# Finer-grained statistics for the last two tiles of the closing layer norm, and a rebalanced sample-row multiply

A Trainium2 kernel in raw Bass, reviewed for correctness before it was run.

## The reference

~~~python
import math
import jax, jax.numpy as jnp
from jax import lax
import numpy as np
D_MODEL = 1024
BATCH = 1
SEQ = 512
DEPTH = 1
DEC_BATCH = 8
DEC_SEQ = 4
PAST_LEN = 256
PAGE_SIZE = 128
HEAD_DIM = 64
H_A = 6
H_B = 6
C_GROUPS = 4
C_GROUP_DIM = 64
W_A = H_A * HEAD_DIM
W_B = H_B * HEAD_DIM
W_C = C_GROUPS * C_GROUP_DIM
MIX_WIDTH = W_A + W_B + W_C
IN_WIDTH = 3 * W_A + 3 * W_B + 2 * W_C
MOBA_BLOCK = 256
MOBA_TOPK = 3
MOBA_QBLOCK = 64
SB_QBLOCK = 128
CHUNK = 128
D_FF = 4 * D_MODEL
DEEPNORM_ALPHA = (2 * DEPTH) ** 0.25
DEEPNORM_BETA = (8 * DEPTH) ** -0.25
LN_EPS = 1e-5
kernel_name = 'hymba_moba_stickbreak_gmlp_deepnorm_step'
def layer_norm(x, g, b):
    xf = x.astype(jnp.float32)
    mu = xf.mean(-1, keepdims=True)
    var = jnp.square(xf - mu).mean(-1, keepdims=True)
    return ((xf - mu) * lax.rsqrt(var + LN_EPS) * g + b).astype(x.dtype)
def alibi_slopes(n):
    def pow2(m):
        start = 2.0 ** (-8.0 / m)
        return [start ** (i + 1) for i in range(m)]
    p = 2 ** int(math.floor(math.log2(n)))
    s = pow2(p)
    if p < n:
        s = s + pow2(2 * p)[0::2][: n - p]
    return jnp.asarray(np.array(s, dtype=np.float32))
def moba_attention(q, k, v, q_pos, slopes, q_block):
    Bn, H, Q, D = q.shape
    L = k.shape[2]
    n_blk = -(-L // MOBA_BLOCK)
    pad = n_blk * MOBA_BLOCK - L
    k = jnp.pad(k, ((0, 0), (0, 0), (0, pad), (0, 0)))
    v = jnp.pad(v, ((0, 0), (0, 0), (0, pad), (0, 0)))
    kb = k.reshape(Bn, H, n_blk, MOBA_BLOCK, D)
    vb = v.reshape(Bn, H, n_blk, MOBA_BLOCK, D)
    k_mean = kb.astype(jnp.float32).mean(3)
    k_sel = min(MOBA_TOPK, n_blk)
    scale = HEAD_DIM ** -0.5
    blk_ids = jnp.arange(n_blk)
    offs = jnp.arange(MOBA_BLOCK)
    bi = jnp.arange(Bn)[:, None, None]
    hi = jnp.arange(H)[None, :, None]
    def attend(args):
        qc, pc = args
        qb = pc.shape[0]
        cur = pc // MOBA_BLOCK
        gate = jnp.einsum('bhqd,bhnd->bhqn', qc.astype(jnp.float32), k_mean)
        gate = jnp.where(blk_ids[None, :] < cur[:, None], gate, -jnp.inf)
        _, top = lax.top_k(gate, k_sel)
        sel_ok = top < cur[:, None]
        cur_b = jnp.broadcast_to(cur[:, None], (Bn, H, qb, 1))
        blocks = jnp.concatenate([top, cur_b], -1)
        ok = jnp.concatenate([sel_ok, jnp.ones(cur_b.shape, bool)], -1)
        ns = blocks.shape[-1]
        flat = blocks.reshape(Bn, H, qb * ns)
        kg = kb[bi, hi, flat].reshape(Bn, H, qb, ns, MOBA_BLOCK, D)
        vg = vb[bi, hi, flat].reshape(Bn, H, qb, ns, MOBA_BLOCK, D)
        kpos = blocks[..., None] * MOBA_BLOCK + offs
        s = jnp.einsum('bhqd,bhqnsd->bhqns', qc, kg).astype(jnp.float32) * scale
        dist = (pc[:, None, None] - kpos).astype(jnp.float32)
        s = s - slopes[:, None, None, None] * dist
        mask = ok[..., None] & (kpos <= pc[:, None, None])
        s = jnp.where(mask, s, -jnp.inf)
        p = jax.nn.softmax(s.reshape(Bn, H, qb, ns * MOBA_BLOCK), axis=-1)
        p = p.reshape(Bn, H, qb, ns, MOBA_BLOCK).astype(v.dtype)
        return jnp.einsum('bhqns,bhqnsd->bhqd', p, vg)
    nq = Q // q_block
    qs = q.reshape(Bn, H, nq, q_block, D).transpose(2, 0, 1, 3, 4)
    ps = q_pos.reshape(nq, q_block)
    out = lax.map(attend, (qs, ps))
    return out.transpose(1, 2, 0, 3, 4).reshape(Bn, H, Q, D)
def stick_breaking_attention(q, k, v, q_pos, q_block):
    Bn, H, Q, D = q.shape
    L = k.shape[2]
    kpos = jnp.arange(L)
    scale = HEAD_DIM ** -0.5
    def attend(args):
        qc, pc = args
        z = jnp.einsum('bhqd,bhld->bhql', qc, k).astype(jnp.float32) * scale
        before = kpos[None, :] < pc[:, None]
        log_keep = jnp.where(before, jax.nn.log_sigmoid(-z), 0.0)
        after = lax.cumsum(log_keep, axis=3, reverse=True) - log_keep
        a = jnp.where(before, jnp.exp(jax.nn.log_sigmoid(z) + after), 0.0)
        return jnp.einsum('bhql,bhld->bhqd', a.astype(v.dtype), v)
    nq = Q // q_block
    qs = q.reshape(Bn, H, nq, q_block, D).transpose(2, 0, 1, 3, 4)
    ps = q_pos.reshape(nq, q_block)
    out = lax.map(attend, (qs, ps))
    return out.transpose(1, 2, 0, 3, 4).reshape(Bn, H, Q, D)
def chunk_spatial_gating(u, v, w_s, b_s):
    Bn, T, G, gd = v.shape
    n = min(T, CHUNK)
    w = jnp.tril(w_s[:, :n, :n])
    vc = v.reshape(Bn, T // n, n, G, gd)
    mix = jnp.einsum('gts,bcsgd->bctgd', w, vc) + jnp.transpose(b_s[:, :n])[:, :, None]
    return u * mix.reshape(Bn, T, G, gd)
def gather_pages(cache_l, page_table):
    g = cache_l[page_table]
    return g.reshape(g.shape[0], g.shape[1] * g.shape[2], g.shape[3], g.shape[4])
def hybrid_layer(h, past, q_pos, moba_qb, sb_qb, slopes, w_in, w_out, w_s, b_s,
                 lnc_g, lnc_b, ln1_g, ln1_b, w_ff1, w_ff2, ln2_g, ln2_b):
    Bn, T, _ = h.shape
    z = h @ w_in
    sizes = (W_A, W_A, W_A, W_B, W_B, W_B, W_C, W_C)
    splits = [sum(sizes[: i + 1]) for i in range(len(sizes) - 1)]
    qa, ka, va, qb, kb, vb, uc, vc = jnp.split(z, splits, axis=-1)
    qa = qa.reshape(Bn, T, H_A, HEAD_DIM)
    ka = ka.reshape(Bn, T, H_A, HEAD_DIM)
    va = va.reshape(Bn, T, H_A, HEAD_DIM)
    qb = qb.reshape(Bn, T, H_B, HEAD_DIM)
    kb = kb.reshape(Bn, T, H_B, HEAD_DIM)
    vb = vb.reshape(Bn, T, H_B, HEAD_DIM)
    if past is None:
        fka, fva, fkb, fvb = ka, va, kb, vb
    else:
        pka, pva, pkb, pvb = past
        fka = jnp.concatenate([pka, ka], axis=1)
        fva = jnp.concatenate([pva, va], axis=1)
        fkb = jnp.concatenate([pkb, kb], axis=1)
        fvb = jnp.concatenate([pvb, vb], axis=1)
    bhld = lambda t: t.transpose(0, 2, 1, 3)
    o_a = moba_attention(bhld(qa), bhld(fka), bhld(fva), q_pos, slopes, moba_qb)
    o_b = stick_breaking_attention(bhld(qb), bhld(fkb), bhld(fvb), q_pos, sb_qb)
    uc = jax.nn.gelu(uc).reshape(Bn, T, C_GROUPS, C_GROUP_DIM)
    vc = layer_norm(jax.nn.gelu(vc).reshape(Bn, T, C_GROUPS, C_GROUP_DIM), lnc_g, lnc_b)
    o_c = chunk_spatial_gating(uc, vc, w_s, b_s)
    mixed = jnp.concatenate([
        o_a.transpose(0, 2, 1, 3).reshape(Bn, T, W_A),
        o_b.transpose(0, 2, 1, 3).reshape(Bn, T, W_B),
        o_c.reshape(Bn, T, W_C)], axis=-1)
    h = layer_norm(DEEPNORM_ALPHA * h + mixed @ w_out, ln1_g, ln1_b)
    f = jnp.square(jax.nn.relu(h @ w_ff1)) @ w_ff2
    h = layer_norm(DEEPNORM_ALPHA * h + f, ln2_g, ln2_b)
    return h, (ka, va, kb, vb, vc.reshape(Bn, T, W_C))
def setup_inputs(seed: int = 0) -> dict:
    key = jax.random.key(seed)
    ks = jax.random.split(key, 24)
    n_pages = PAST_LEN // PAGE_SIZE
    n_used = DEC_BATCH * n_pages
    n_pool = n_used + n_used // 4
    f32 = jnp.float32
    nrm = lambda k, shape, s: jax.random.normal(k, shape, f32) * s
    cshape = (DEPTH, n_pool, PAGE_SIZE, H_A, HEAD_DIM)
    cshape_b = (DEPTH, n_pool, PAGE_SIZE, H_B, HEAD_DIM)
    page_table = jax.random.permutation(ks[6], n_pool)[:n_used].astype(jnp.int32).reshape(DEC_BATCH, n_pages)
    w_in = nrm(ks[7], (DEPTH, D_MODEL, IN_WIDTH), D_MODEL ** -0.5)
    col = jnp.arange(IN_WIDTH)
    is_value = ((col >= 2 * W_A) & (col < 3 * W_A)) | ((col >= 3 * W_A + 2 * W_B) & (col < 3 * W_A + 3 * W_B))
    w_in = w_in * jnp.where(is_value, DEEPNORM_BETA, 1.0).astype(f32)
    return {
        'x_prompt': nrm(ks[0], (BATCH, SEQ, D_MODEL), 1.0),
        'x_sample': nrm(ks[1], (DEC_BATCH, DEC_SEQ, D_MODEL), 1.0),
        'cache_k_a': nrm(ks[2], cshape, 1.0),
        'cache_v_a': nrm(ks[3], cshape, 1.0),
        'cache_k_b': nrm(ks[4], cshape_b, 1.0),
        'cache_v_b': nrm(ks[5], cshape_b, 1.0),
        'page_table': page_table,
        'ln_in_g': 1.0 + nrm(ks[8], (D_MODEL,), 0.02),
        'ln_in_b': nrm(ks[9], (D_MODEL,), 0.02),
        'w_in': w_in,
        'w_out': nrm(ks[10], (DEPTH, MIX_WIDTH, D_MODEL), MIX_WIDTH ** -0.5 * DEEPNORM_BETA),
        'w_spatial': nrm(ks[11], (DEPTH, C_GROUPS, CHUNK, CHUNK), CHUNK ** -0.5),
        'b_spatial': 1.0 + nrm(ks[12], (DEPTH, C_GROUPS, CHUNK), 0.1),
        'ln_c_g': 1.0 + nrm(ks[13], (DEPTH, C_GROUPS, C_GROUP_DIM), 0.02),
        'ln_c_b': nrm(ks[14], (DEPTH, C_GROUPS, C_GROUP_DIM), 0.02),
        'ln1_g': 1.0 + nrm(ks[15], (DEPTH, D_MODEL), 0.02),
        'ln1_b': nrm(ks[16], (DEPTH, D_MODEL), 0.02),
        'w_ff1': nrm(ks[17], (DEPTH, D_MODEL, D_FF), D_MODEL ** -0.5 * DEEPNORM_BETA),
        'w_ff2': nrm(ks[18], (DEPTH, D_FF, D_MODEL), D_FF ** -0.5 * DEEPNORM_BETA),
        'ln2_g': 1.0 + nrm(ks[19], (DEPTH, D_MODEL), 0.02),
        'ln2_b': nrm(ks[20], (DEPTH, D_MODEL), 0.02),
    }
def reference(x_prompt, x_sample, cache_k_a, cache_v_a, cache_k_b, cache_v_b, page_table,
              ln_in_g, ln_in_b, w_in, w_out, w_spatial, b_spatial, ln_c_g, ln_c_b,
              ln1_g, ln1_b, w_ff1, w_ff2, ln2_g, ln2_b):
    slopes = alibi_slopes(H_A)
    hp = layer_norm(x_prompt, ln_in_g, ln_in_b)
    hs = layer_norm(x_sample, ln_in_g, ln_in_b)
    pos_p = jnp.arange(SEQ, dtype=jnp.int32)
    pos_s = PAST_LEN + jnp.arange(DEC_SEQ, dtype=jnp.int32)
    st_p = []
    st_s = []
    for l in range(DEPTH):
        params = (w_in[l], w_out[l], w_spatial[l], b_spatial[l], ln_c_g[l], ln_c_b[l],
                  ln1_g[l], ln1_b[l], w_ff1[l], w_ff2[l], ln2_g[l], ln2_b[l])
        hp, sp = hybrid_layer(hp, None, pos_p, min(MOBA_QBLOCK, SEQ), min(SB_QBLOCK, SEQ), slopes, *params)
        past = (gather_pages(cache_k_a[l], page_table), gather_pages(cache_v_a[l], page_table),
                gather_pages(cache_k_b[l], page_table), gather_pages(cache_v_b[l], page_table))
        hs, ss = hybrid_layer(hs, past, pos_s, 1, DEC_SEQ, slopes, *params)
        st_p.append(sp)
        st_s.append(ss)
    k_a_prompt = jnp.stack([s[0] for s in st_p])
    v_a_prompt = jnp.stack([s[1] for s in st_p])
    k_b_prompt = jnp.stack([s[2] for s in st_p])
    v_b_prompt = jnp.stack([s[3] for s in st_p])
    k_a_sample = jnp.stack([s[0] for s in st_s])
    v_a_sample = jnp.stack([s[1] for s in st_s])
    k_b_sample = jnp.stack([s[2] for s in st_s])
    v_b_sample = jnp.stack([s[3] for s in st_s])
    v_c_sample = jnp.stack([s[4] for s in st_s])
    return (hp, hs, k_a_prompt, v_a_prompt, k_b_prompt, v_b_prompt,
            k_a_sample, v_a_sample, k_b_sample, v_b_sample, v_c_sample)
_drawn_inputs = setup_inputs
def setup_inputs(seed=0):
    import zlib
    import numpy as np
    out = dict(_drawn_inputs(seed))
    spreads = {}
    factors = {'b_spatial': 2.86,
     'ln_c_b': 2.917,
     'ln1_g': 7.824,
     'ln1_b': 7.8,
     'ln2_g': 8.055,
     'ln2_b': 8.361}
    for name, (base, spread) in spreads.items():
        noise = np.random.default_rng([zlib.crc32(name.encode()), seed]).standard_normal(out[name].shape)
        drawn = base * np.exp(spread * noise) if base else spread * noise
        out[name] = __import__('jax').numpy.asarray(drawn.astype(out[name].dtype))
    for name, factor in factors.items():
        out[name] = (out[name] * factor).astype(out[name].dtype)
    return out
~~~

## The kernel before

This version passed the check below.

Parts that the change does not touch are left out, as marked.

~~~python
from contextlib import ExitStack
import numpy as np
from concourse import mybir
ALU = mybir.AluOpType
ACT = mybir.ActivationFunctionType
AX_X = mybir.AxisListType.X
F32 = mybir.dt.float32
F32R = mybir.dt.float32r
I32 = mybir.dt.int32
P = 128
D_MODEL = 1024
KT = D_MODEL // P
SEQ = 512
NB = 8
NQ = 4
NS = NB * NQ
T = SEQ + NS
QT = SEQ // P
CUT = NS + 2 * P
WIDE = (T - CUT, CUT)
SAMPLES, PROMPT = slice(0, NS), slice(NS, T)
HD = 64
H = 6
PAIRS = H // 2
W_ATT = H * HD
GROUPS = 4
W_C = GROUPS * HD
PAST = 256
PAGE = 128
PAGES = PAST // PAGE
CHUNK = 128
D_FF = 4 * D_MODEL
SCALE = HD ** -0.5
ALPHA = 2 ** 0.25
EPS = 1e-5
MOBA_BLOCK = 256
MOBA_TOPK = 3
assert max(SEQ, PAST + NQ) <= 2 * MOBA_BLOCK and MOBA_TOPK >= 2
SLOPES = [0.25, 0.0625, 0.015625, 0.00390625, 0.5, 0.125]
NEG = -1e30
SK = PAST + NS
IN_UNITS = 22
OUT_UNITS = D_MODEL // P
FG = 4
NG = D_FF // (P * FG)
FF_UNITS = 2 * NG * FG
UNITS = IN_UNITS + OUT_UNITS + FF_UNITS
STAGE = 2
RING = 4
ITEMS = 2 * PAIRS * QT * 2
STRASSEN = 2
ROUNDS = NG - STRASSEN
PRODUCTS = 7
PART = KT * P // 2
PARTS = 2 * PRODUCTS + 2 * FG
W_AT = (8, 9, 10, 4, 5, 6, 7, 0, 1, 2, 3)
EVEN = T // 2
UP_BANKS = 6
K_RING = 8
K_EARLY = 2
K_SLOT = (*range(8), 2, 3, 4, 5, 6, 7, 2, 3)
V_IN_KEYS = {(1, 2): 0, (1, 3): 1, (3, 0): 0, (3, 1): 1, (3, 2): 4, (3, 3): 5}
X_ORDER = (QT, *range(QT))
C_TILE = (2, 3, 0, 1)
Y_ORDER = (0, 1, QT, 2, 3)
def tile_cols(t):
    return SAMPLES if t == QT else slice(NS + P * t, NS + P * (t + 1))
def _pack(*sizes):
    at, out = 0, {}
# ... lines 70 to 73 left out
CONST, CONSTS = _pack(("ident", P), ("below_neg", P), ("upto", P), ("mean", P))
S_CONST, S_CONSTS = _pack(("s_bias", 2 * SK), ("s_neg", 2 * SK), ("s_head", W_ATT),
                          ("s_pick", 16), ("s_chunk", NS))
S_ROWS = 4 * SK
def hybrid_layer(nc, x_prompt, x_sample, weights, cache_k_a, cache_v_a, cache_k_b, cache_v_b,
# ... lines 79 to 88 left out
    kv_sample = [[o.rearrange("l b t h d -> (l b t) (h d)") for o in kv]
                 for kv in ((k_a_sample, v_a_sample), (k_b_sample, v_b_sample))]
    rows = [P] * QT + [NS]
    with ExitStack() as ctx:
        def sb(name, shape, dt=F32, to=None):
            return (to or ctx).enter_context(nc.sbuf_tensor(name, shape, dt))
        def sem(name):
            return ctx.enter_context(nc.semaphore(name))
# ... lines 97 to 136 left out
        z_c = sb("z_c", [P, 4, T], to=after_x)
        k_new = [sb(f"k_new{y}", [P, PAIRS, NS], to=after_x) for y in range(2)]
        kv_new = [sb(f"kv_new{y}", [NS, 2, W_ATT], to=after_x) for y in range(2)]
        pr = ExitStack()
        k_tok1 = sb("k_tok1", [P, QT, P], to=pr)
# ... lines 142 to 166 left out
        v_s = sb("v_s", [P, 4, (QT + 1) * GROUPS], to=sa)
        wbd = sb("wbd", [NS, GROUPS, NS], to=sa)
        lnc_col = sb("lnc_col", [P, 2], to=sa)
        bsp = sb("bsp", [P, 2, CHUNK], to=sa)
# ... lines 171 to 179 left out
        after_x.close()
        ff = ExitStack()
        sd_c = sb("sd_c", [P, 2, 3], to=ff)
        rstd_c = sb("rstd_c", [P, 2, 3], to=ff)
        rstd_d = sb("rstd_d", [P, 2, 3, P], to=ff)
        norm1 = ExitStack()
        sq = sb("sq", [P, KT, CUT], to=norm1)
        r_sum = sb("r_sum", [P, T], to=norm1)
        sq_sum = sb("sq_sum", [P, T], to=norm1)
        norm1.close()
        t_sum0 = sb("t_sum0", [P, KT // 2, EVEN], to=ff)
        after_t = sb("after_t", [P, P], to=ff)
        w_raw2 = sb("w_raw2", [P, STAGE, KT * P], to=ff)
        head = ExitStack()
        relu = sb("relu", [P, FG, T], to=head)
        head.close()
        kept = sb("kept", [P, 2, 4, EVEN], to=ff)
        hid = sb("hid", [P, 2, T], to=ff)
        up = ExitStack()
        t_hi = sb("t_hi", [P, 3, KT // 2, EVEN], F32R, to=up)
        t_lo = sb("t_lo", [P, 3, KT // 2, EVEN], F32R, to=up)
        t_late = ExitStack()
        t_sum1 = sb("t_sum1", [P, KT // 2, EVEN], to=t_late)
        t_sum2 = sb("t_sum2", [P, KT // 2, EVEN], to=t_late)
        t_late.close()
        s_sum = sb("s_sum", [P, 4, PART], to=up)
        after_s = sb("after_s", [P, P], to=up)
        up.close()
        wo = ExitStack()
        wo_hi = sb("wo_hi", [P, OUT_UNITS - RING, KT * P], F32R, to=wo)
        wo_lo = sb("wo_lo", [P, OUT_UNITS - RING, KT * P], F32R, to=wo)
        wo.close()
        ln2 = sb("ln2", [P, 2, D_MODEL], to=ff)
        gb = sb("gb", [2, D_MODEL], to=ff)
        y_pair = sb("y_pair", [P, 2], to=ff)
        y_rows = sb("y_rows", [2, P], to=ff)
        y_n = sb("y_n", [P, QT + 1, D_MODEL], to=ff)
        y_st = sb("y_st", [P, QT + 1, 12], to=ff)
        y_mv = sb("y_mv", [P, QT + 1, 2], to=ff)
        y_sd = sb("y_sd", [P, QT + 1], to=ff)
        y_rs = sb("y_rs", [P, QT + 1], to=ff)
        y_sh = sb("y_sh", [P, QT + 1], to=ff)
        ff.close()
        acc = ctx.enter_context(nc.psum_tensor("acc", [P, 4, 512], F32))
        s_bank = [ctx.enter_context(nc.psum_tensor(f"s_bank{j}", [P, 512], F32)) for j in range(2)]
        t_bank = ctx.enter_context(nc.psum_tensor("t_bank", [P, 512], F32))
        o_bank = ctx.enter_context(nc.psum_tensor("o_bank", [P, 512], F32))
        def c_(name, r=P, lo=0, hi=None):
            where, t = (CONST, cst) if name in CONST else (S_CONST, s_cst)
            at, n = where[name]
            if t is s_cst and at < S_ROWS:
                t = s_rows
            elif t is s_cst:
                at -= S_ROWS
            return t[0:r, at + lo:at + (n if hi is None else hi)]
# ... lines 235 to 312 left out
        head_squared, head_hi_done = sem("head_squared"), sem("head_hi_done")
        ln2_loaded = sem("ln2_loaded")
        y_turned = sem("y_turned")
        y_stat, y_aggregated = [sem(f"y_stat{o}") for o in range(QT + 1)], sem("y_aggregated")
        y_std = sem("y_std")
        y_rec = sem("y_rec")
        y_copied = sem("y_copied")
        y_pool_done = sem("y_pool_done")
        y_dve_done = sem("y_dve_done")
        y_written = sem("y_written")
        def x_rows_sb(t):
            return xin[0:rows[t], t, :]
        def x_step(q):
            hf, k = 1 - q // KT, q % KT
# ... lines 327 to 331 left out
            return acc[:, (q + 2) % 4, 0:WIDE[OUT_ORDER[q][0]]]
        def item(n):
            i, s = divmod(n, 8)
            return i, s, s // 2, s % 2, P * (s // 2 + 1)
        OWN = (slice(0, HD), slice(HD, P))
        Q_PARTS = (slice(0, 2 * P), slice(2 * P, SEQ))
        def k_st(i):
            return (m_hi, m_lo)[i % 2][:, 6:8, PROMPT]
        def s_score_bank(gi):
            return t_bank if gi else s_bank[0]
        def pt_bank(n):
            return t_bank[:, :] if n % 2 == 0 else acc[:, 2, :]
        def y_banks(o):
            return ((s_bank[0][:, :], s_bank[1][:, :]), (t_bank[:, :], o_bank[:, :]),
                    (acc[:, 2, :], acc[:, 3, :]))[o % 3]
        def last_bank(q):
            return acc[:, q % (4 if q < KT else 2), 0:WIDE[1 - q // KT]]
        TURNS = [(0, 0), (1, 0), (0, 1), (1, 1), (2, 0), (2, 1), (3, 0), (4, 0), (3, 1), (4, 1)]
        def turned(o, j):
            return TURNS.index((o, j)) + 1
        def keys_of(n):
            slot = K_SLOT[n]
            return k_t0[:, slot] if slot < K_EARLY else k_t[:, slot - K_EARLY]
        def keys_sem(n):
            return kp_loaded[K_SLOT[n]], 16 * PAGES * (K_SLOT[:n].count(K_SLOT[n]) + 1)
        def values_of(gi, b4, pg):
            if (gi, b4) in V_IN_KEYS:
                return keys_of(V_IN_KEYS[gi, b4])[:, pg].rearrange("p c k -> p (c k)")
            if gi == 1:
                return w_raw[:, b4, W_ATT * pg:W_ATT * (pg + 1)]
            return v_pg[:, b4 - 1, pg, :] if b4 else v_pg0[:, pg, :]
        def values_sem(gi, b4):
            return vp_loaded[4 * (gi % 2) + b4], 16 * PAGES * (gi // 2 + 1)
        NORM_TILES = ((2, P), (3, CUT // 3))
        def norm_bank(hf):
# ... lines 367 to 370 left out
        MLP_HEAD = [("up", 0), ("up", 1), ("down", 0)]
        MLP_TAIL = [("last", NG - 1)]
        UPS, DOWNS = FG, KT
# ... lines 374 to 378 left out
        OUT_ORDER = [(0, m) for m in range(RING)] + [(1, 0)] + [(0, m) for m in range(RING, KT)] \
            + [(1, m) for m in range(1, KT)]
        ACT0, DVE0 = act_reads(FF0), dve_reads(FF0)
        DVE_END = DVE0 + STRASSEN * UPS + NG * 2 * DOWNS
        UP_PAIRS = 2 * ROUNDS
        LAST_PART = ROUNDS * PARTS
        ALL_PARTS = LAST_PART + 2 * FG
        STEPS = 2 * PRODUCTS + 2 * DOWNS
# ... lines 387 to 443 left out
        LEFT, RIGHT = slice(0, EVEN), slice(EVEN, T)
        @block.sync
        def _(sp):
# ... lines 447 to 562 left out
                    load_part(v)
            def load_part(v):
                sp.dma_start(raw_at(v), weights[FF0 + 3 * FG + v]).then_inc(raw_sem(v)[0], 16)
            mlp(sp, segment, rounds)
            sp.wait_ge(half_done, HALF0 + STEPS * (ROUNDS - 1) + 2 * PRODUCTS)
            for j, row in enumerate((ln2_g, ln2_b)):
                sp.dma_start(gb[j:j + 1, :], row).then_inc(gb_loaded, 16)
            for j, row in enumerate((ln2_g, ln2_b)):
                sp.dma_start(ln2[:, j, :], row.to_broadcast([P, D_MODEL])).then_inc(ln2_loaded, 16)
            def store(o, j, done, count):
                t = Y_ORDER[o]
                dst = y_prompt[0, P * t:P * (t + 1), :] if t < QT else y_sample.rearrange("b t d -> (b t) d")
                sp.wait_ge(done, count)
                sp.dma_start(dst[:, 512 * j:512 * (j + 1)],
                             y_n[0:rows[t], o, 512 * j:512 * (j + 1)]).then_inc(y_written, 16)
            for n in range(5):
                store(n // 2, (1, 0)[n % 2], y_pool_done, 2 * (n + 1))
            store(4, 0, y_dve_done, 3)
            store(2, 0, y_pool_done, 12)
            store(4, 1, y_dve_done, 4)
            sp.wait_ge(y_written, 16 * 2 * (QT + 1))
            for j in range(2):
                sp.wait_ge(kv_out[j], 16 * 6)
            sp.wait_ge(samples_written, 16 * 5)
        @block.gpsimd
        def _(pool):
            def lo_part(slot, stage, u):
                pool.wait_ge(hi_done, u - 1)
                for a in range(0, KT * P, 2 * P):
                    part = slice(a, a + 2 * P)
                    op = pool.tensor_tensor(w_lo[:, slot, part], w_raw[:, stage, part],
                                            w_hi[:, slot, part].bitcast(F32), ALU.subtract)
                op.then_inc(lo_done, 1)
            pool.memset(eps[:, :], EPS).then_inc(zeroed, 1)
            pool.memset(eps1[:, :], EPS / ALPHA ** 2).then_inc(eps1_set, 1)
            for y in range(2):
                pool.memset(qbd[y][:, :, :, :], 0.0).then_inc(zeroed, 1)
# ... lines 600 to 645 left out
            for g in range(GROUPS):
                pool.tensor_tensor(wbd[:, g, :], wbd[:, g, :], c_("s_chunk", NS), ALU.mult).then_inc(wsp_ready, 1)
            for u in range(IN_UNITS + RING, FF0):
                pool.wait_ge(hi_done, u - 1)
# ... lines 650 to 660 left out
                    hi, lo = part_at(i)
                    src, _ = part_from(i)
                    pool.wait_ge(part_hi, i + 1)
                    for a in range(0, PART, 2 * P):
                        cols = slice(a, a + 2 * P)
                        op = pool.tensor_tensor(lo[:, cols], src[:, cols], hi[:, cols].bitcast(F32), ALU.subtract)
                    op.then_inc(part_lo, 1)
            mlp(pool, segment, rounds)
            pool.wait_ge(ln2_loaded, 32)
            pool.wait_ge(part_lo, ALL_PARTS)
            for k in range(KT):
                cols = slice(P * k, P * (k + 1))
                pool.tensor_tensor(w_raw[:, 0, cols], ln2[:, 0, cols], c_("ident"), ALU.mult).then_inc(diag_ready, 1)
            for n in range(6):
                o, j = n // 2, (1, 0)[n % 2]
                r, cols = rows[Y_ORDER[o]], slice(512 * j, 512 * (j + 1))
                y = y_n[0:r, o, cols]
                pool.wait_ge(y_copied, n + 1)
                pool.tensor_tensor(y, y, ln2[0:r, 0, cols], ALU.mult).then_inc(y_pool_done, 1)
                pool.wait_ge(y_pool_done, 2 * n + 1)
                pool.tensor_tensor(y, y, ln2[0:r, 1, cols], ALU.add).then_inc(y_pool_done, 1)
            pool.wait_ge(y_pool_done, 12)
        @block.scalar
        def _(act):
            def hi_part(slot, stage, u, used, loaded):
                if used is not None:
                    act.wait_ge(half_done, used)
                act.wait_ge(w_loaded[stage], loaded)
                act.activation(w_hi[:, slot, :], w_raw[:, stage, :], ACT.Copy).then_inc(hi_done, 1)
            def hi_unit(u):
                hi_part(u % RING, u % STAGE, u, max(3, 2 * (u - RING + 1)), 16 * (u // STAGE + 1))
            act.wait_ge(zeroed, 1)
            act.activation(warm[:, :], eps[:, :], ACT.Sqrt)
            def x_std_step(o):
                t = X_ORDER[o]
                r = rows[t]
                act.wait_ge(x_stat, 3 * (o + 1))
                act.activation(x_sd[0:r, t:t + 1], x_mv[0:r, t, 1:2], ACT.Sqrt,
                               bias=eps[0:r, 0:1]).then_inc(x_std, 1)
            def x_normal(o, cols):
                t = X_ORDER[o]
                r = rows[t]
                act.wait_ge(x_factors, 2 * (o + 1))
                act.activation(xin[0:r, t, cols], xin[0:r, t, cols], ACT.Identity, bias=x_sh[0:r, t:t + 1],
# ... lines 705 to 763 left out
            def stack_q_hi(i, part):
# ... lines 765 to 769 left out
                for h in range(2):
                    src = z_q[i % 2][OWN[h], NS + cols.start:NS + cols.stop]
                    for order in range(2):
                        act.activation(q_st[OWN[h ^ order], h, order, cols], src, ACT.Copy).then_inc(q_stack_hi, 1)
# ... lines 774 to 864 left out
            def keep_s_probs(g):
                act.wait_ge(s_probs_turned, g + 1)
                act.activation(s_pt[:, 0:2, :], o_bank[:, 0:2 * P], ACT.Copy).then_inc(s_probs_copied, 1)
                act.activation(s_pt[0:NS, 2, :], o_bank[0:NS, 2 * P:3 * P], ACT.Copy).then_inc(s_probs_copied, 1)
            keep_s_probs(0)
            s_softmax(1)
# ... lines 871 to 877 left out
            for gi in range(1, 5):
# ... lines 879 to 882 left out
                if gi == 4:
                    act.wait_ge(v_sample, 2)
                    act.dma_start(v_c_sample.rearrange("l b t c -> (l b t) c"),
                                  vt[0:NS, QT, :]).then_inc(samples_written, 16)
                    act.wait_ge(kv_new_ready, 6)
                    for yy in range(2):
# ... lines 889 to 1035 left out
            for o in range(QT + 1):
                r = rows[Y_ORDER[o]]
                act.wait_ge(y_aggregated, o + 1)
                act.activation(y_sd[0:r, o:o + 1] if o != 3 else y_pair[:, 1:2], y_mv[0:r, o, 1:2], ACT.Sqrt,
                               bias=eps[0:r, 0:1]).then_inc(y_std, 1)
                if o >= 3:
                    continue
                act.wait_ge(y_rec, 2 * (o + 1))
                for j in (1, 0):
                    act.activation(y_n[0:r, o, 512 * j:512 * (j + 1)], y_banks(o)[j][0:r, :], ACT.Identity,
                                   bias=y_sh[0:r, o:o + 1], scale=y_rs[0:r, o:o + 1]).then_inc(y_copied, 1)
            act.wait_ge(y_rows_turned, 1)
            act.activation(y_rows[:, :], acc[0:2, 0, 0:P], ACT.Copy).then_inc(y_rows_copied, 1)
            act.wait_ge(y_rec, 7)
            for j in range(2):
                act.wait_ge(y_gained, j + 1)
                cols = slice(512 * j, 512 * (j + 1))
                act.activation(y_n[:, 3, cols], acc[:, 2 + j, :], ACT.Copy, scale=y_rs[:, 3:4]).then_inc(y_act_done, 1)
                act.wait_ge(y_act_done, j + 1)
                act.dma_start(y_prompt[0, P * Y_ORDER[3]:P * (Y_ORDER[3] + 1), cols],
                              y_n[:, 3, cols]).then_inc(y_written, 16)
        @block.vector
        def _(dve):
            def x_scale(o):
                t = X_ORDER[o]
                r = rows[t]
                dve.wait_ge(x_std, o + 1)
                dve.reciprocal(x_rs[0:r, t:t + 1], x_sd[0:r, t:t + 1]).then_inc(x_factors, 1)
# ... lines 1064 to 1066 left out
            def x_stats(o, j):
                t = X_ORDER[o]
                r = rows[t]
                dve.wait_ge(x_half_loaded[t] if t < 2 and j == 0 else x_loaded[t], 16)
                dve.bn_stats(x_st[0:r, t, 6 * j:6 * j + 6],
                             xin[0:r, t, 512 * j:512 * (j + 1)]).then_inc(x_stat, 1)
                if j:
                    dve.wait_ge(x_stat, 3 * o + 2)
                    dve.bn_aggr(x_mv[0:r, t, :], x_st[0:r, t, :]).then_inc(x_stat, 1)
            def x_value(q):
                hf, k, bank, other = x_step(q)
# ... lines 1078 to 1130 left out
            def stack_q_lo(i, part):
                cols = Q_PARTS[part]
                for h in range(2):
                    dve.wait_ge(q_stack_hi, 8 * i + 4 * part + 2 * h + 1)
                    z = z_q[i % 2][OWN[h], NS + cols.start:NS + cols.stop]
                    hi = q_st[OWN[h], h, 0, cols].bitcast(F32)
                    for order in range(2):
# ... lines 1138 to 1182 left out
            for n in range(ITEMS + 4):
# ... lines 1184 to 1190 left out
                if n < ITEMS and s == 2:
                    y, p = divmod(i, PAIRS)
                    dve.wait_ge(kv_turned, 3 * i + 3)
                    dve.tensor_copy(kv_new[y][:, :, P * p:P * (p + 1)],
                                    acc[0:NS, 3, 0:2 * P].rearrange("t (w c) -> t w c", w=2)).then_inc(kv_new_ready, 1)
                if i >= 1 and s == 3:
                    dve.wait_ge(mhi_ready, i)
# ... lines 1198 to 1240 left out
            dve.wait_ge(vt_zero, 1)
            dve.tensor_copy(vt[0:NS, QT, :], s_bank[1][0:NS, 2 * P:4 * P]).then_inc(vt_copied, 1)
            dve.wait_ge(vt_read, 1)
            dve.wait_ge(vt_copied, 2)
# ... lines 1245 to 1257 left out
            tmp = vsq[:, :, :].rearrange("p t c -> p (t c)")
            def mix(j, cols, src, at, parts, width):
                done = 2 * (j + (2 if at >= 2 * SEQ else 0))
                n = parts * width
                tj = tmp[:, at:at + n].rearrange("p (c t) -> p c t", t=width)
                row = bsp[:, j, 0:width].rearrange("p (o t) -> p o t", o=1).to_broadcast([P, parts, width])
                dve.scalar_tensor_tensor(tj, src.rearrange("p (c t) -> p c t", t=width), lnc_col[:, j:j + 1], row,
                                         ALU.mult, ALU.add).then_inc(mix_steps, 1)
# ... lines 1266 to 1271 left out
            for gi in range(1, 5):
# ... lines 1273 to 1297 left out
                if gi == 3:
                    dve.wait_ge(mix_ready, 3)
                    for j in range(2):
                        mix(j, SAMPLES, s_bank[1][:, 64 + NS * j:64 + NS * (j + 1)], 2 * SEQ + NS * j, NB, NQ)
                if gi == 3:
                    mix_rest(2, SAMPLES)
                    dve.wait_ge(lnc_loaded, 32)
                    own = vt[0:NS, QT, :]
                    dve.tensor_tensor(own, own, lnc[0:NS, 0, :], ALU.mult).then_inc(v_sample, 1)
                    dve.wait_ge(v_sample, 1)
                    dve.tensor_tensor(own, own, lnc[0:NS, 1, :], ALU.add).then_inc(v_sample, 1)
            def centre(hf, ks):
                dve.wait_ge(mean_ready, hf + 1)
# ... lines 1311 to 1372 left out
            dve.wait_ge(rstd_spread, 2)
            for k in range(KT + 2):
                if k < KT:
                    normed(1, k)
                if k >= 2:
                    h1_rest(1, k - 2)
            def up_tile(j, par, cols, sq_sem, sq_count, hi_sem, hi_count):
                dve.tensor_tensor(hid[:, j % 2, cols], relu[:, j, cols], relu[:, j, cols], ALU.mult).then_inc(sq_sem, 1)
                dve.wait_ge(sq_sem, sq_count)
                dve.tensor_copy(m_hi[:, FG * par + j, cols], hid[:, j % 2, cols]).then_inc(hi_sem, 1)
                dve.wait_ge(hi_sem, hi_count)
                return dve.tensor_tensor(m_lo[:, FG * par + j, cols], hid[:, j % 2, cols],
                                         m_hi[:, FG * par + j, cols].bitcast(F32), ALU.subtract)
            def norm2_stats(o, j):
                r = rows[Y_ORDER[o]]
                dve.wait_ge(y_turned, turned(o, j))
                dve.bn_stats(y_st[0:r, o, 6 * j:6 * j + 6], y_banks(o)[j][0:r, :]).then_inc(y_stat[o], 1)
            def norm2_aggregate(o):
                r = rows[Y_ORDER[o]]
                dve.wait_ge(y_stat[o], 2)
                dve.bn_aggr(y_mv[0:r, o, :], y_st[0:r, o, :]).then_inc(y_aggregated, 1)
            def norm2_scale(o):
                r = rows[Y_ORDER[o]]
                dve.wait_ge(y_std, o + 1)
                dve.reciprocal(y_rs[0:r, o:o + 1],
                               y_sd[0:r, o:o + 1] if o != 3 else y_pair[:, 1:2]).then_inc(y_rec, 1)
                if o < 3:
                    dve.wait_ge(y_rec, 2 * o + 1)
                    dve.scalar_tensor_tensor(y_sh[0:r, o:o + 1], y_mv[0:r, o, 0:1], -1.0, y_rs[0:r, o:o + 1],
                                             ALU.mult, ALU.mult).then_inc(y_rec, 1)
            def norm2_centre(o, j):
                cols = slice(512 * j, 512 * (j + 1))
                dve.scalar_tensor_tensor(y_n[:, o, cols], y_banks(o)[j], y_mv[:, o, 0:1], ln2[:, 0, cols],
                                         ALU.subtract, ALU.mult).then_inc(y_dve_done, 1)
            def norm2_finish(o, j, centred_count):
                cols = slice(512 * j, 512 * (j + 1))
                dve.wait_ge(y_dve_done, centred_count)
                dve.scalar_tensor_tensor(y_n[:, o, cols], y_n[:, o, cols], y_rs[:, o:o + 1], ln2[:, 1, cols],
                                         ALU.mult, ALU.add).then_inc(y_dve_done, 1)
            def segment(kind, par, prev, c):
                if kind == "up" and prev is None:
# ... lines 1414 to 1477 left out
                else:
                    for q in range(2 * DOWNS):
                        hf, m = 1 - q // DOWNS, q % DOWNS
                        if q in (DOWNS + 1, DOWNS + 2, DOWNS + 4):
                            norm2_scale((DOWNS + 1, DOWNS + 2, DOWNS + 4).index(q))
                        dve.wait_ge(half_done, c["tile"] * 2 + q + 1)
                        dve.tensor_tensor(res[:, m, halves(hf)], res[:, m, halves(hf)],
                                          last_bank(q), ALU.add).then_inc(acc_dve, 1)
                        if q in (DOWNS - 2, DOWNS - 1):
                            norm2_stats(q - DOWNS + 2, 0)
                        if q in (DOWNS, DOWNS + 1):
                            norm2_stats(q - DOWNS, 1)
                            norm2_aggregate(q - DOWNS)
                        if q in (DOWNS + 2, DOWNS + 3):
                            norm2_stats(2, q - DOWNS - 2)
                        if q == DOWNS + 3:
                            norm2_aggregate(2)
                        if q == DOWNS + 5:
                            norm2_stats(3, 0)
                            norm2_stats(4, 0)
            def up_rest(j, par):
                dve.wait_ge(hid_hi_done, FG + j + 1)
                dve.tensor_tensor(m_lo[:, FG * par + j, :], hid[:, j % 2, :], m_hi[:, FG * par + j, :].bitcast(F32),
                                  ALU.subtract).then_inc(hid_lo_done, 1)
            def t_add(out, one, other):
                dve.tensor_tensor(out[:, :, :], one, other, ALU.subtract).then_inc(t_summed, 1)
            def t_rest(n, src, hi, lo):
                dve.wait_ge(norm1_hi, 2 * KT + n + 1)
                dve.tensor_tensor(lo, src[:, :, :], hi.bitcast(F32), ALU.subtract).then_inc(norm1_lo, 1)
            def s_sums(n):
                t, p = divmod(n, 2)
                v = 2 * FG * t + 2 * p
                if n:
                    dve.wait_ge(part_lo, PARTS * ((n - 1) // 2) + PRODUCTS * ((n - 1) % 2) + 5)
                dve.wait_ge(*raw_sem(v))
                dve.wait_ge(*raw_sem(v + 1))
                a11, a12 = raw_at(v)[:, 0:PART], raw_at(v)[:, PART:2 * PART]
# ... lines 1515 to 1561 left out
                        dve.scalar_tensor_tensor(hid[:, 1, :], hid[:, 1, :], 0.0, hid[:, 1, :], ALU.max,
                                                 ALU.mult).then_inc(hid_squared, 1)
                    if t + 1 < ROUNDS:
                        s_sums(2 * t + 2)
                    for m in range(DOWNS):
                        for hf in range(2):
                            dve.wait_ge(half_done, HALF0 + STEPS * t + 2 * PRODUCTS + 2 * m + hf + 1)
                            dve.tensor_tensor(res[:, m, halves(hf)], res[:, m, halves(hf)],
                                              acc[:, 2 * (m % 2) + hf, 0:WIDE[hf]], ALU.add).then_inc(acc_dve, 1)
                        if m == 0 and t + 1 < ROUNDS:
                            s_more(2 * t + 2)
                        if m == 2:
                            hidden_rest(n)
                        if m == 4 and t + 1 < ROUNDS:
                            s_sums(2 * t + 3)
                            s_more(2 * t + 3)
            mlp(dve, segment, rounds)
            norm2_stats(3, 1)
            norm2_aggregate(3)
            dve.wait_ge(y_aggregated, 4)
            dve.tensor_scalar(y_pair[:, 0:1], y_mv[:, 3, 0:1], -1.0, None, ALU.mult).then_inc(y_mean_neg, 1)
            norm2_stats(4, 1)
            norm2_aggregate(4)
            norm2_scale(3)
            dve.wait_ge(ln2_loaded, 32)
            dve.wait_ge(y_aggregated, 5)
            norm2_centre(4, 0)
            norm2_scale(4)
            norm2_centre(4, 1)
            dve.wait_ge(y_rec, 8)
            norm2_finish(4, 0, 1)
            norm2_finish(4, 1, 2)
            dve.wait_ge(y_dve_done, 4)
        @block.tensor
        def _(pe):
            def spin(count, width=SEQ):
                zeros = qbd[0][:, :, :, :].rearrange("p b c q -> p (b c q)")
                for _ in range(count):
                    pe.matmul(acc[:, 0, 0:width], zeros[:, 0:P], zeros[:, 0:width], start=True, stop=True)
            def turn_x(q, t):
                hf, k, bank, _ = x_step(q)
                at = 0 if t == QT else NS + P * t if t < 2 else P * (t - 2)
                mm = pe.transpose(bank[:, at:at + rows[t]], xin[0:rows[t], t, P * k:P * (k + 1)], ident(rows[t]))
                if t in (1, 3):
                    mm.then_inc(xt_ready, 1)
            pe.wait_ge(zeroed, 2)
            spin(4)
            pe.wait_ge(const_loaded, 32)
            for o, t in enumerate((QT, 0, 1)):
                pe.wait_ge(x_norm, o + 1)
# ... lines 1612 to 1717 left out
            def turn_kv(i, s):
# ... lines 1719 to 1729 left out
                else:
                    for w in range(2):
                        mm = pe.transpose(acc[0:NS, 3, P * w:P * (w + 1)], src[:, w, SAMPLES], ident(P))
                mm.then_inc(kv_turned, 1)
            def s_scores(gi):
# ... lines 1735 to 1824 left out
            for ct in range(2):
                mm = pe.transpose(s_bank[1][0:NS, P * (2 + ct):P * (3 + ct)], z_c[:, 2 + ct, SAMPLES], ident(P))
            mm.then_inc(vt_ready, 1)
            def turn_s_probs(g):
# ... lines 1829 to 1834 left out
                pe.transpose(o_bank[:, P:2 * P], s_prob[:, P:2 * P], ident(P))
                pe.transpose(o_bank[0:NS, 2 * P:3 * P], s_prob[:, 2 * P:SK], ident(P)).then_inc(s_probs_turned, 1)
            def s_values(g):
                y = g // 2
# ... lines 1839 to 1841 left out
                for pg in range(PAGES + 1):
                    for b4 in range(4):
# ... lines 1844 to 1849 left out
                        else:
                            mm = pe.matmul(s_bank[0][r, 0:W_ATT], s_pt[0:NS, 2, r], kv_new[y][:, 1, :], start=False,
                                           stop=True, tile_position=(0, 32 * b4))
                mm.then_inc(s_values_done, 1)
# ... lines 1854 to 1872 left out
            def mix_samples():
                pe.wait_ge(s_lo_done, 3)
                pe.wait_ge(wsp_ready, 2 * GROUPS)
                for j in range(2):
                    for g2 in range(2):
                        g = 2 * j + g2
                        mm = pe.matmul(s_bank[1][HD * g2:HD * (g2 + 1), 64 + NS * j:64 + NS * (j + 1)],
                                       vt[0:NS, QT, HD * g:HD * (g + 1)], wbd[:, g, :], start=True, stop=True)
                mm.then_inc(mix_ready, 1)
            def offset_rows():
# ... lines 1883 to 2008 left out
            def segment(kind, par, prev, c):
# ... lines 2010 to 2048 left out
                            a, d = (0, 2 * (m - 1)) if m else (-first[0], -first[1])
                            pe.wait_ge(acc_act, c["act"] + a)
                            pe.wait_ge(acc_dve, c["dve"] + d)
                            both_halves((FF0 + j) % RING, lambda f: slice(2 * P * f + P * mj, 2 * P * f + P * (mj + 1)),
                                        m_hi, m_lo, [FG * par + f for f in range(FG)], 2 * (m % 2))
                else:
                    pe.wait_ge(hid_lo_done, (c["down"] + 1) * FG)
                    pe.wait_ge(up_kept, 2 * UP_PAIRS)
                    pe.wait_ge(up_added, 7 * UP_PAIRS)
                    for q in range(2 * DOWNS):
                        hf, m = 1 - q // DOWNS, q % DOWNS
                        if q < DOWNS and m % 2 == 0:
                            pe.wait_ge(part_lo, LAST_PART + m + 2)
                        if q <= KT:
                            pe.wait_ge(acc_dve, c["dve"] + (q - 3 if q >= 4 else 0 if q >= 2 else -2))
                        else:
                            pe.wait_ge(acc_dve, c["dve"] + q - 1)
                        down_part(LAST_PART + 2 * (m // 2), m % 2, par, last_bank(q), hf)
                        if q in (5, 6):
                            pe.wait_ge(acc_dve, c["dve"] + 4)
                            turn_stream(q - 5, 0)
                        if q == KT:
                            pe.wait_ge(acc_dve, c["dve"] + KT)
                            turn_stream(0, 1)
                            turn_stream(1, 1)
                        if q == KT + 1:
                            turn_stream(2, 0)
                            turn_stream(2, 1)
                        if q == KT + 5:
                            pe.wait_ge(acc_dve, c["dve"] + KT + 4)
                            pe.wait_ge(y_copied, 2)
                            turn_stream(3, 0)
                            pe.wait_ge(y_copied, 4)
                            turn_stream(4, 0)
            def turn_stream(o, j, ms=range(4)):
                t = Y_ORDER[o]
                for m in ms:
                    mm = pe.transpose(y_banks(o)[j][0:rows[t], P * m:P * (m + 1)],
                                      res[:, 4 * j + m, tile_cols(t)], ident(P))
                if ms[-1] == 3:
                    mm.then_inc(y_turned, 1)
            mlp(pe, segment, rounds)
            pe.wait_ge(acc_dve, DVE_END - 1)
            pe.wait_ge(diag_ready, KT)
            pe.wait_ge(y_copied, 6)
            for o in (3, 4):
                turn_stream(o, 1, range(3))
            pe.wait_ge(acc_dve, DVE_END)
            for o in (3, 4):
                turn_stream(o, 1, range(3, 4))
            for j in range(2):
                for m in range(4):
                    pe.matmul(acc[:, 2 + j, P * m:P * (m + 1)], res[:, 4 * j + m, tile_cols(Y_ORDER[3])],
                              w_raw[:, 0, P * (4 * j + m):P * (4 * j + m + 1)], start=(m == 0), stop=False)
            pe.wait_ge(y_mean_neg, 1)
            pe.wait_ge(y_std, 4)
            pe.transpose(acc[0:2, 0, 0:P], y_pair[:, :], ident(P)).then_inc(y_rows_turned, 1)
            pe.wait_ge(y_rows_copied, 1)
            pe.wait_ge(gb_loaded, 32)
            for j in range(2):
                pe.matmul(acc[:, 2 + j, :], y_rows[:, :], gb[:, 512 * j:512 * (j + 1)], start=False,
                          stop=True).then_inc(y_gained, 1)
def constants():
    c = np.zeros((P, CONSTS + SEQ), np.float32)
# ... lines 2113 to 2139 left out
    put("s_pick", (bb // NQ == b) & (bb % NQ == q) & (h < H))
    a, d = np.arange(NS)[:, None], np.arange(NS)[None, :]
    put("s_chunk", (a // NQ == d // NQ) & (a % NQ <= d % NQ))
    return c, s
def split_units(w_in, w_out, w_ff1, w_ff2):
# ... lines 2145 to 2154 left out
    def down(g):
        rows = w_ff2[P * FG * g:P * FG * (g + 1)]
        return [columns(rows, 2 * P * j, 2 * P) for j in range(FG)]
    units += up(0)
    for g in range(1, NG):
# ... lines 2160 to 2164 left out
_OUTS = [("y_prompt", (1, SEQ, D_MODEL)), ("y_sample", (NB, NQ, D_MODEL)),
# ... lines 2166 to 2170 left out
def kernel(x_prompt, x_sample, cache_k_a, cache_v_a, cache_k_b, cache_v_b, page_table, ln_in_g,
# ... lines 2172 to 2193 left out
    for name, v in arrays.items():
        arrays[name] = v = np.ascontiguousarray(v)
        args.append(nc.dram_tensor(name, v.shape, mybir.dt.from_np(v.dtype), kind="ExternalInput").ap())
    for name, shape in _OUTS:
        args.append(nc.dram_tensor(name, shape, F32, kind="ExternalOutput").ap())
# ... lines 2199 to 2202 left out
~~~

## The change

The change shortens the tail of the final layer norm. For the last two prompt tiles, the second half of each row is turned and measured in 256-column quarters. The first of those quarters is turned before the last down product instead of after it, and `bn_aggr` then merges four records. One gain multiply for the sample rows moves from the Pool engine to VectorE, and the semaphore counts are renumbered to match.

~~~diff
--- before.py
+++ after.py
@@ -213,9 +213,9 @@
         gb = sb("gb", [2, D_MODEL], to=ff)
         y_pair = sb("y_pair", [P, 2], to=ff)
         y_rows = sb("y_rows", [2, P], to=ff)
         y_n = sb("y_n", [P, QT + 1, D_MODEL], to=ff)
-        y_st = sb("y_st", [P, QT + 1, 12], to=ff)
+        y_st = sb("y_st", [P, QT + 1, 24], to=ff)
         y_mv = sb("y_mv", [P, QT + 1, 2], to=ff)
         y_sd = sb("y_sd", [P, QT + 1], to=ff)
         y_rs = sb("y_rs", [P, QT + 1], to=ff)
         y_sh = sb("y_sh", [P, QT + 1], to=ff)
@@ -345,9 +345,9 @@
             return ((s_bank[0][:, :], s_bank[1][:, :]), (t_bank[:, :], o_bank[:, :]),
                     (acc[:, 2, :], acc[:, 3, :]))[o % 3]
         def last_bank(q):
             return acc[:, q % (4 if q < KT else 2), 0:WIDE[1 - q // KT]]
-        TURNS = [(0, 0), (1, 0), (0, 1), (1, 1), (2, 0), (2, 1), (3, 0), (4, 0), (3, 1), (4, 1)]
+        TURNS = [(0, 0), (1, 0), (0, 1), (1, 1), (2, 0), (2, 1), (3, 0), (4, 0), (3, 2), (4, 2), (3, 3), (4, 3)]
         def turned(o, j):
             return TURNS.index((o, j)) + 1
         def keys_of(n):
             slot = K_SLOT[n]
@@ -576,11 +576,11 @@
                 sp.dma_start(dst[:, 512 * j:512 * (j + 1)],
                              y_n[0:rows[t], o, 512 * j:512 * (j + 1)]).then_inc(y_written, 16)
             for n in range(5):
                 store(n // 2, (1, 0)[n % 2], y_pool_done, 2 * (n + 1))
-            store(4, 0, y_dve_done, 3)
-            store(2, 0, y_pool_done, 12)
-            store(4, 1, y_dve_done, 4)
+            store(4, 0, y_dve_done, 4)
+            store(2, 0, y_pool_done, 11)
+            store(4, 1, y_dve_done, 5)
             sp.wait_ge(y_written, 16 * 2 * (QT + 1))
             for j in range(2):
                 sp.wait_ge(kv_out[j], 16 * 6)
             sp.wait_ge(samples_written, 16 * 5)
@@ -674,13 +674,16 @@
             for n in range(6):
                 o, j = n // 2, (1, 0)[n % 2]
                 r, cols = rows[Y_ORDER[o]], slice(512 * j, 512 * (j + 1))
                 y = y_n[0:r, o, cols]
-                pool.wait_ge(y_copied, n + 1)
-                pool.tensor_tensor(y, y, ln2[0:r, 0, cols], ALU.mult).then_inc(y_pool_done, 1)
-                pool.wait_ge(y_pool_done, 2 * n + 1)
+                if n < 5:
+                    pool.wait_ge(y_copied, n + 1)
+                    pool.tensor_tensor(y, y, ln2[0:r, 0, cols], ALU.mult).then_inc(y_pool_done, 1)
+                    pool.wait_ge(y_pool_done, 2 * n + 1)
+                else:
+                    pool.wait_ge(y_dve_done, 1)
                 pool.tensor_tensor(y, y, ln2[0:r, 1, cols], ALU.add).then_inc(y_pool_done, 1)
-            pool.wait_ge(y_pool_done, 12)
+            pool.wait_ge(y_pool_done, 11)
         @block.scalar
         def _(act):
             def hi_part(slot, stage, u, used, loaded):
                 if used is not None:
@@ -1386,12 +1389,17 @@
             def norm2_stats(o, j):
                 r = rows[Y_ORDER[o]]
                 dve.wait_ge(y_turned, turned(o, j))
                 dve.bn_stats(y_st[0:r, o, 6 * j:6 * j + 6], y_banks(o)[j][0:r, :]).then_inc(y_stat[o], 1)
+            def norm2_quarters(o, j, qs):
+                dve.wait_ge(y_turned, turned(o, j))
+                for q in qs:
+                    dve.bn_stats(y_st[:, o, 6 * q:6 * q + 6],
+                                 y_banks(o)[q // 2][:, 256 * (q % 2):256 * (q % 2 + 1)]).then_inc(y_stat[o], 1)
             def norm2_aggregate(o):
-                r = rows[Y_ORDER[o]]
-                dve.wait_ge(y_stat[o], 2)
-                dve.bn_aggr(y_mv[0:r, o, :], y_st[0:r, o, :]).then_inc(y_aggregated, 1)
+                r, parts = rows[Y_ORDER[o]], 2 if o < 3 else 4
+                dve.wait_ge(y_stat[o], parts)
+                dve.bn_aggr(y_mv[0:r, o, :], y_st[0:r, o, 0:6 * parts]).then_inc(y_aggregated, 1)
             def norm2_scale(o):
                 r = rows[Y_ORDER[o]]
                 dve.wait_ge(y_std, o + 1)
                 dve.reciprocal(y_rs[0:r, o:o + 1],
@@ -1492,10 +1500,17 @@
                             norm2_stats(2, q - DOWNS - 2)
                         if q == DOWNS + 3:
                             norm2_aggregate(2)
                         if q == DOWNS + 5:
-                            norm2_stats(3, 0)
-                            norm2_stats(4, 0)
+                            norm2_quarters(3, 0, range(2))
+                            norm2_quarters(4, 0, range(2))
+                            dve.wait_ge(ln2_loaded, 32)
+                            dve.wait_ge(y_copied, 6)
+                            dve.tensor_tensor(y_n[0:NS, 2, 0:512], y_n[0:NS, 2, 0:512], ln2[0:NS, 0, 0:512],
+                                              ALU.mult).then_inc(y_dve_done, 1)
+                        if q == DOWNS + 6:
+                            norm2_quarters(3, 2, range(2, 3))
+                            norm2_quarters(4, 2, range(2, 3))
             def up_rest(j, par):
                 dve.wait_ge(hid_hi_done, FG + j + 1)
                 dve.tensor_tensor(m_lo[:, FG * par + j, :], hid[:, j % 2, :], m_hi[:, FG * par + j, :].bitcast(F32),
                                   ALU.subtract).then_inc(hid_lo_done, 1)
@@ -1575,24 +1590,24 @@
                         if m == 4 and t + 1 < ROUNDS:
                             s_sums(2 * t + 3)
                             s_more(2 * t + 3)
             mlp(dve, segment, rounds)
-            norm2_stats(3, 1)
+            norm2_quarters(3, 3, range(3, 4))
             norm2_aggregate(3)
             dve.wait_ge(y_aggregated, 4)
             dve.tensor_scalar(y_pair[:, 0:1], y_mv[:, 3, 0:1], -1.0, None, ALU.mult).then_inc(y_mean_neg, 1)
-            norm2_stats(4, 1)
+            norm2_quarters(4, 3, range(3, 4))
             norm2_aggregate(4)
             norm2_scale(3)
             dve.wait_ge(ln2_loaded, 32)
             dve.wait_ge(y_aggregated, 5)
             norm2_centre(4, 0)
             norm2_scale(4)
             norm2_centre(4, 1)
             dve.wait_ge(y_rec, 8)
-            norm2_finish(4, 0, 1)
-            norm2_finish(4, 1, 2)
-            dve.wait_ge(y_dve_done, 4)
+            norm2_finish(4, 0, 2)
+            norm2_finish(4, 1, 3)
+            dve.wait_ge(y_dve_done, 5)
         @block.tensor
         def _(pe):
             def spin(count, width=SEQ):
                 zeros = qbd[0][:, :, :, :].rearrange("p b c q -> p (b c q)")
@@ -2062,8 +2077,12 @@
                         if q <= KT:
                             pe.wait_ge(acc_dve, c["dve"] + (q - 3 if q >= 4 else 0 if q >= 2 else -2))
                         else:
                             pe.wait_ge(acc_dve, c["dve"] + q - 1)
+                        if q == 2 * DOWNS - 1:
+                            pe.wait_ge(y_copied, 4)
+                            for o in (3, 4):
+                                turn_stream(o, 1, range(2))
                         down_part(LAST_PART + 2 * (m // 2), m % 2, par, last_bank(q), hf)
                         if q in (5, 6):
                             pe.wait_ge(acc_dve, c["dve"] + 4)
                             turn_stream(q - 5, 0)
@@ -2084,16 +2103,17 @@
                 t = Y_ORDER[o]
                 for m in ms:
                     mm = pe.transpose(y_banks(o)[j][0:rows[t], P * m:P * (m + 1)],
                                       res[:, 4 * j + m, tile_cols(t)], ident(P))
-                if ms[-1] == 3:
+                if ms[-1] in (1, 3):
                     mm.then_inc(y_turned, 1)
             mlp(pe, segment, rounds)
             pe.wait_ge(acc_dve, DVE_END - 1)
             pe.wait_ge(diag_ready, KT)
             pe.wait_ge(y_copied, 6)
             for o in (3, 4):
-                turn_stream(o, 1, range(3))
+                pe.wait_ge(y_stat[o], 3)
+                turn_stream(o, 1, range(2, 3))
             pe.wait_ge(acc_dve, DVE_END)
             for o in (3, 4):
                 turn_stream(o, 1, range(3, 4))
             for j in range(2):
~~~

## The check

The check is the build for the chip, then a run in the instruction-level simulator with its race detector on. The run must end, and the outputs must be finite and agree with the reference within bounds. The ways it can end:

A. it passes
B. a data race: two accesses to the same memory (SBUF, PSUM or DRAM) that nothing orders, a PSUM bank conflict among them
C. a semaphore race: a wait that different increments can meet, or an increment or clear that is not ordered with a wait and can change what the wait sees
D. deadlock or hang: instructions wait on each other for ever, whether the build finds the cycle, the simulator stops, or the run times out
E. NaN or inf turns up in an output or on the way
F. wrong values: finite, but they differ from the reference by more than the check allows
G. a read of memory that was never written or still holds another tile's data, or an access out of bounds
H. the build refuses the kernel: no space, an operand or instruction that the hardware rules do not allow, or a check of the builder such as low-precision accumulation
I. the chip stops the program with an error

## The review, before the run

**Turn counts.** `turn_stream` now increments `y_turned` when `ms[-1] in (1, 3)`. The tensor engine's order is (0,0), (1,0), (0,1), (1,1), (2,0), (2,1), (3,0), (4,0), which gives 1 to 8. At q=15 the two `range(2)` calls give 9 and 10. The `range(2, 3)` calls end in 2 and add nothing. The `range(3, 4)` calls give 11 and 12. This is exactly the new `TURNS`, with (3,2)=9, (4,2)=10, (3,3)=11 and (4,3)=12. No shown call still looks up (3,1) or (4,1).

**Early transposes at q=15.** They read `res[:, 4]` and `res[:, 5]` in the columns of tiles 2 and 3, which are the hf=0 half. Those are the adds of q=12 and q=13. The wait just above is `c["dve"] + q - 1` = c+14, so the add of q=13 is complete. The targets are `s_bank[1]` and `o_bank`. Their old contents (o=0 and o=1, j=1) were read by ScalarE, and `pe.wait_ge(y_copied, 4)` covers all four copies. The old `bn_stats` reads precede those copies through `y_aggregated`, `y_std` and `y_rec`.

**Bank conflict between quarters.** This place deserves the least trust, because quarter 2 and block m=2 share a bank. VectorE reads columns 0:256 of `s_bank[1]`, and the tensor engine later writes 256:384 of it. `pe.wait_ge(y_stat[o], 3)` orders them: quarters 0 and 1 give 2, and quarter 2 gives 3. The same holds for `o_bank` with `y_stat[4]`. Quarter 3 waits for 11 or 12, after the last write to its bank. While (3,3) is read, the tensor engine writes only `o_bank`, then `acc`.

**Deadlock.** VectorE at q=14 waits for turns 9 and 10. The tensor engine issues them before the q=15 product and needs only the q=13 add and `y_copied` 4, both already met. VectorE at q=13 waits for `y_copied` 6. That needs `y_aggregated` 3 (q=11) and `y_rec` 6 (`norm2_scale(2)` at q=12), so nothing later on VectorE is involved. `y_stat` 3 comes from VectorE at q=14, before it waits on the q=15 product, which the tensor engine has already issued.

**Moved multiply.** VectorE waits for `ln2_loaded` 32 and `y_copied` 6, then writes `y_n[0:NS, 2, 0:512]` and raises `y_dve_done` to 1. Pool's n=5 is o=2, j=0, the same slice. It waits for `y_dve_done` 1 before adding. Pool's n=4 touches columns 512:1024 only.

**Renumbered counts.** `y_pool_done` is 5×2+1 = 11, and both the store and Pool's final wait use 11. `y_dve_done` counts multiply 1, centres 2 and 3, finishes 4 and 5. The finishes wait for 2 and 3, the stores for 4 and 5, and the final wait is 5. `y_written` still receives ten increments of 16.

**Statistics.** For o<3, `parts` is 2 and reads `0:12`, as before. For o=3 and o=4 all 24 values are written, and `y_stat` reaches 4 before `bn_aggr`. Each quarter holds 256 elements, so the merge is exact apart from rounding.

**Space.** `y_st` grows by 240 bytes per partition. The group from `ln2` to `y_sh` is now about 33.9 KB. It shares addresses with `up`, which takes 2×13056+8192+512 = 34816 bytes, so the peak does not grow. The shifted small tensors still lie inside the last slot of `s_sum`, as before. Its readers finish before the final products that gate these writes, through `part_lo` and `half_done`.

**Operands.** The VectorE multiply has both SBUF inputs starting at partition 0. The quarter reads are contiguous fp32 within one bank.

Chances: A 92%, B 2%, C 1%, D 2%, E 0.5%, F 1%, G 0.5%, H 1%, I 0%.

Forecast: A

## The result

The version passed the check. It also gave the right result on a Trainium2 chip.

## An earlier try

An earlier version of this change failed with a data race:

~~~text
PsumBankConflict: PSUM bank conflict (core 0): PE WRITE(s_bank1) and the earlier DVE READ(s_bank1) both use PSUM bank 5, partitions 0-31, and nothing orders them: the earlier instruction is DVE instruction #790 and engine PE is only synchronized with DVE instructions through #789. Two engines may not access one 2048-byte PSUM bank within the same 32-partition quadrant at the same time, reads included and whether or not their bytes overlap (here partitions 0-127 on DVE and 0-127 on PE): the bank is one single-ported RAM per partition and the hardware does not arbitrate. On trn2 the NEFF runs to completion and NRT reports TRAINIUM_NC_ERROR_TYPE_PSUM_COLLISION (NRT_EXEC_COMPLETED_WITH_ERR, code 1004), a colliding read can return corrupted data and a colliding Activation or DVE write is mostly dropped; measured for every pairing of a PE write, an Activation read or write and a DVE read or write in one block, clean across quadrants and across banks. Order the two with a semaphore wait, or put them on different banks. (neuron-cc's scheduler fences such pairs, in a pass concourse does not run; Tile serializes the accesses to each PSUM bank.)
[cut]
~~~

From that version to this one:

~~~diff
--- before.py
+++ after.py
@@ -2105,18 +2105,19 @@
                     mm = pe.transpose(y_banks(o)[j][0:rows[t], P * m:P * (m + 1)],
                                       res[:, 4 * j + m, tile_cols(t)], ident(P))
                 if ms[-1] in (1, 3):
                     mm.then_inc(y_turned, 1)
             mlp(pe, segment, rounds)
             pe.wait_ge(acc_dve, DVE_END - 1)
             pe.wait_ge(diag_ready, KT)
             pe.wait_ge(y_copied, 6)
             for o in (3, 4):
+                pe.wait_ge(y_stat[o], 3)
                 turn_stream(o, 1, range(2, 3))
             pe.wait_ge(acc_dve, DVE_END)
             for o in (3, 4):
                 turn_stream(o, 1, range(3, 4))
             for j in range(2):
                 for m in range(4):
                     pe.matmul(acc[:, 2 + j, P * m:P * (m + 1)], res[:, 4 * j + m, tile_cols(Y_ORDER[3])],
                               w_raw[:, 0, P * (4 * j + m):P * (4 * j + m + 1)], start=(m == 0), stop=False)
             pe.wait_ge(y_mean_neg, 1)
~~~

## Which parts matter

Each of these was run through the same check:

- the change without its part at lines 580 to 682 (from `store(4, 0, y_dve_done, 3)`) of the kernel before: failed with a data race ("RaceCondition: Single-core race (core 0) / READ(y_n) without proper synchronization with prior op WRITE(y_n) which is DVE instruction #788, but this READ is only synchronized with DVE instructions through #781. / Prior Instruction I-4514 : DVE TensorTensor wait:S[y_copied]>=6 out=[dt.float32@y_n_set+2048:[[5120, 32], [1, 512]]] in=[dt.float32@y_n_set+2048:[[5120, 32], [1, 512]], dt.float32@ln2_set:[[2048, 32], [1, 512]]] op=AluOpType.mult  update:S[y_dve_done]++1")
- the change without its part at lines 1592 to 2066 (from `norm2_finish(4, 0, 1)`) of the kernel before: deadlocked ("DeadlockException: Deadlock detected! / simulate(): machine quiescent with 52 timeline(s) still parked — deadlock: /   core 0 I-10510: parked on DeviceAcquire { device: Engine { engine: PE, component: WAIT_STAGE }, role: OTHER, parts: DeviceParts { mask: 65535, mode: 0 } }")

## Why

**One bank, two engines.** In its q=14 trip VectorE reads quarter 2 of both streams, columns 0:256 of `s_bank[1]` for o=3 and of `o_bank` for o=4. After the last product the tensor engine writes columns 256:384 of the same banks. The PSUM page keeps engines apart by bank and 32-partition quadrant, so disjoint columns are no protection.

The line that orders them is `pe.wait_ge(y_stat[o], 3)`. Quarters 0 and 1 raise `y_stat[o]` to 2, and quarter 2 raises it to 3.

The earlier try lacked only this line and failed with "PE WRITE(s_bank1) and the earlier DVE READ(s_bank1)", the tensor engine being "only synchronized with DVE instructions through #789". The nearest wait there on a VectorE count was `pe.wait_ge(acc_dve, DVE_END - 1)`, which the q=14 add meets. In VectorE's order the moved multiply is followed by that add and then by the quarter 2 read of o=3. A tool message numbers the multiply #788, so the add is #789 and the read #790. The wait stopped one instruction short.

**The early transposes.** At q=15 the tensor engine has waited for `c["dve"] + q - 1`, fourteen adds, so `res[:, 4]` and `res[:, 5]` are final. `pe.wait_ge(y_copied, 4)` covers ScalarE's copies out of the two banks. These transposes also raise `y_turned` to 9 and 10.

The run that left out lines 1592 to 2066 lost them, and it deadlocked. In tensor engine order, `pe.wait_ge(y_stat[o], 3)` stands before the `range(3, 4)` transposes, which would then be the first to raise `y_turned` to 9. In VectorE order, the wait for 9 in `norm2_quarters(3, 2, range(2, 3))` stands before the `bn_stats` that raises `y_stat[3]` to 3. So the tensor engine waits for VectorE and VectorE waits for the tensor engine. The printed message names only a parked PE instruction; the cycle itself is read from the code.

**The moved multiply.** VectorE writes `y_n[0:NS, 2, 0:512]`, and Pool's n=5 adds to the same slice after `pool.wait_ge(y_dve_done, 1)`.

With the SP and Pool part left out, the run reported "READ(y_n) without proper synchronization" against the multiply, "only synchronized with DVE instructions through #781". Counting back from #788: four quarter reads are #787 to #784, the q=13 add is #783, and the q=12 add is #782. #781 is then the last instruction of `norm2_scale(2)`, which raises `y_rec` to 6. ScalarE's copies for o=2 wait for that, so the count matches the old Pool wait on `y_copied` 6. That wait shows the data copied, not multiplied by VectorE. Had the order been added alone, the old Pool code would have applied the gain twice (not run).

**The counts.** Pool raises `y_pool_done` to 5×2+1 = 11, the value SP and Pool wait for. `y_dve_done` is 1 after the multiply, 2 and 3 after the centres, and 4 and 5 after the finishes. Had the old numbers stayed in SP, `store(4, 0, y_dve_done, 3)` would have been released by the second centre, before any finish, and a wait for `y_pool_done` 12 would never have been met. No run isolates either slip: the left-out run stopped at the Pool race, and it kept the old Pool code too, which counts to 12.

**The statistics.** For o=3 and o=4, `bn_aggr` reads 24 values after `y_stat[o]` reaches 4. Four records of 256 elements replace two of 512.

**Not settled.** No run tests the finish counts, the `y_copied` 4 wait or the larger `y_st` alone. Nothing shows whether the change saves time.

## On a chip

This version gave the right result on a Trainium2 chip, so that question is answered for the run made. By the PSUM page, a bank collision needs both engines in one bank at the same time, and a read near the edge of the overlap can be wrong without an error, so the ordering rests on the simulator's check and the `y_stat` wait. How the earlier try behaves on a chip is not run.

## The review in hindsight

The forecast was right, and it rested on the right line. The review called the sharing of one bank by quarter 2 and block m=2 the place that "deserves the least trust", and closed it with "`pe.wait_ge(y_stat[o], 3)` orders them: quarters 0 and 1 give 2, and quarter 2 gives 3." That is the one line the earlier try lacked.

The turn counts and the deadlock paragraph were also decisive. They trace turns 9 and 10 to the q=15 transposes issued ahead of the last product, and the run without those transposes deadlocked. The paragraph on the moved multiply names the same slice on both engines and the wait between them, which the other left-out run shows to be needed.

One step could have gone further. The review did not say why the neighbouring `pe.wait_ge(acc_dve, DVE_END - 1)` is not enough. That wait is met by the q=14 add, which comes just before the quarter 2 read in VectorE's order.

## What to carry to other kernels

When a PSUM tile is measured in pieces while other pieces are still being written, order reader and writer by bank, since disjoint columns still conflict. Check that the wait covers the last reading instruction, because a wait on the instruction just before it leaves that read open. When work moves between engines, give the new producer its own count and renumber every wait on both semaphores whose count the move shifts. When increments are split among more instructions, trace that none of them stands, directly or through another engine, behind a wait that needs it.
